# A change to a kernel

A Trainium2 kernel in Tile. Each change is traced through the code before it is run; then its result is given, and at the end why.

## The inputs

From the reference program:

~~~python
D_MODEL = 1024
BATCH = 1
SEQ = 1024
DEPTH = 2
HEAD_DIM = 64
N_FOX_HEADS = D_MODEL // (2 * HEAD_DIM)
N_RET_HEADS = D_MODEL // (2 * HEAD_DIM)
FOX_WIDTH = N_FOX_HEADS * HEAD_DIM
RET_WIDTH = N_RET_HEADS * HEAD_DIM
MIX_WIDTH = FOX_WIDTH + RET_WIDTH
D_FF = -(-8 * D_MODEL // (3 * 128)) * 128
CONV_WIDTH = 3
PLE_DIM = 256
Q_BLOCK = 128
RET_CHUNK = 128
ROPE_BASE = 10000.0
NORM_EPS = 1e-6
GN_EPS = 1e-5
IN_SIZES = (FOX_WIDTH, FOX_WIDTH, FOX_WIDTH, N_FOX_HEADS, RET_WIDTH, RET_WIDTH, RET_WIDTH, RET_WIDTH)
IN_WIDTH = sum(IN_SIZES)
SPLIT_POINTS = tuple(int(v) for v in np.cumsum(IN_SIZES)[:-1])
kernel_name = "hymba_fox_retnet_convffn_ple"
_drawn_inputs = setup_inputs
def setup_inputs(seed: int = 0) -> dict:
    key = jax.random.key(seed)
    ks = jax.random.split(key, 16)
    nrm = jax.random.normal
    f32 = jnp.float32
    return {
        'x': nrm(ks[0], (BATCH, SEQ, D_MODEL), f32),
        'p': nrm(ks[1], (DEPTH, BATCH, SEQ, PLE_DIM), f32),
        'attn_norm_w': 1.0 + 0.05 * nrm(ks[2], (DEPTH, D_MODEL), f32),
        'w_in': nrm(ks[3], (DEPTH, D_MODEL, IN_WIDTH), f32) * D_MODEL ** -0.5,
        'forget_bias': 2.0 + 0.1 * nrm(ks[4], (DEPTH, N_FOX_HEADS), f32),
        'w_out': nrm(ks[5], (DEPTH, MIX_WIDTH, D_MODEL), f32) * MIX_WIDTH ** -0.5,
        'ffn_norm_w': 1.0 + 0.05 * nrm(ks[6], (DEPTH, D_MODEL), f32),
        'w_up': nrm(ks[7], (DEPTH, D_MODEL, 2 * D_FF), f32) * D_MODEL ** -0.5,
        'conv_w': nrm(ks[8], (DEPTH, CONV_WIDTH, D_FF), f32) * CONV_WIDTH ** -0.5,
        'conv_b': 0.01 * nrm(ks[9], (DEPTH, D_FF), f32),
        'w_down': nrm(ks[10], (DEPTH, D_FF, D_MODEL), f32) * D_FF ** -0.5,
        'ple_norm_w': 1.0 + 0.05 * nrm(ks[11], (DEPTH, D_MODEL), f32),
        'w_ple_gate': nrm(ks[12], (DEPTH, D_MODEL, D_MODEL), f32) * D_MODEL ** -0.5,
        'w_ple_proj': nrm(ks[13], (DEPTH, PLE_DIM, D_MODEL), f32) * PLE_DIM ** -0.5,
        'final_norm_w': 1.0 + 0.05 * nrm(ks[14], (D_MODEL,), f32),
    }
def setup_inputs(seed=0):
    import zlib
    import numpy as np
    out = dict(_drawn_inputs(seed))
    spreads = {}
    factors = {'forget_bias': 87.504, 'conv_b': 8.0, 'ple_norm_w': 5.422}
    for name, (base, spread) in spreads.items():
        noise = np.random.default_rng([zlib.crc32(name.encode()), seed]).standard_normal(out[name].shape)
        drawn = base * np.exp(spread * noise) if base else spread * noise
        out[name] = __import__('jax').numpy.asarray(drawn.astype(out[name].dtype))
    for name, factor in factors.items():
        out[name] = (out[name] * factor).astype(out[name].dtype)
    return out
~~~

## The kernel

This version passes the check below.

~~~python
from contextlib import ExitStack
import numpy as np
import concourse.bass as bass
import concourse.tile as tile
from concourse import mybir
from concourse._compat import with_exitstack
F32 = mybir.dt.float32
F32R = mybir.dt.float32r
AF = mybir.ActivationFunctionType
ALU = mybir.AluOpType
AX = mybir.AxisListType
PSUM = bass.MemoryType.PSUM
DRAM = bass.MemoryType.DRAM
DEPTH = 2
D = 1024
T = 1024
P = 128
KC = D // P
NB = T // P
HD = 64
NH = 8
DFF = 2816
FC = DFF // P
PLE = 256
EPS = 1e-6
GN_EPS = 1e-5
BIG = 1e30
FVW = 264
PIECES = ((0,512),(512,512))
NW_ATTN, NW_FFN, NW_PLE, NW_FINAL = 0, 1, 2, 6
@with_exitstack
def trunk(ctx, tc, ap):
    nc = tc.nc
    const = ctx.enter_context(tc.tile_pool(name="const", bufs=1))
    sb = ctx.enter_context(tc.tile_pool(name="sb", bufs=1))
    ps = ctx.enter_context(tc.tile_pool(name="ps", bufs=1, space=PSUM))
    dr = ctx.enter_context(tc.tile_pool(name="dr", bufs=2, space=DRAM))
    BUFS = dict(st=6, tp=5, L=4, c=3, u=16, mh=9)
    def G(tag, name, dt=F32, shape=(P, T)):
        return sb.tile(list(shape), dt, name=name, tag=tag, bufs=BUFS[tag])
    def dpsum():
        return ps.tile([P, T], F32, name="d", tag="d", bufs=2)
    def spsum():
        return ps.tile([P, 512], F32, name="s", tag="s", bufs=4)
    def hb(name, dt=F32):
        return sb.tile([P, 512], dt, name=name, tag="hb", bufs=4)
    def small(name, shape, dt=F32, bufs=2):
        return sb.tile(list(shape), dt, name=name, tag=name, bufs=bufs)
    def cload(name, shape, src):
        t = const.tile(list(shape), F32, name=name)
        nc.sync.dma_start(t, src)
        return t
    def split(dst_hi, dst_lo, src, eng=None):
        nc.scalar.copy(dst_hi, src)
        (eng or nc.vector).tensor_tensor(dst_lo, src, dst_hi.bitcast(F32), op=ALU.subtract)
    def split_scaled(dst_hi, dst_lo, src, scale):
        nc.scalar.activation(dst_hi, src, AF.Copy, scale=scale)
        nc.vector.scalar_tensor_tensor(dst_lo, src, scale, dst_hi.bitcast(F32), op0=ALU.mult, op1=ALU.subtract)
    def load_w(src, kk, width, eng):
        raw = sb.tile([P, kk, width], F32, name="wr", tag="wr", bufs=2)
        nc.sync.dma_start(raw, src)
        hi = sb.tile([P, kk, width], F32R, name="wh", tag="wh", bufs=2)
        lo = sb.tile([P, kk, width], F32R, name="wl", tag="wl", bufs=2)
        split(hi, lo, raw, eng)
        return hi, lo
    def weight_order():
        V, G_ = nc.vector, nc.gpsimd
        for l in range(DEPTH):
            qk = lambda j: (ap["wqk"][l, j], KC, P, G_)
            tm = lambda j: [(ap["wtm"][l, j, i], 4, 256, G_) for i in range(2)]
            fv0 = [(ap["wfv"][l][i], 4, FVW, G_) for i in range(2)]
            yield from [qk(0), qk(4)] + fv0 + [qk(1), qk(5), qk(2), qk(6)] + tm(0) + [qk(3), qk(7)]
            yield from tm(1) + [qk(8), qk(12)] + tm(3) + [qk(9), qk(13), qk(10), qk(14)] + tm(2) + tm(4) + [qk(11), qk(15)]
            yield from [(ap["wproj"][l, i], 8, P, V) for i in range(2)]
            yield from [(ap["wout"][l, m], KC, P, V) for m in range(KC)]
            for kind, at in ffn_order:
                if kind == "up":
                    yield from [(ap["wup"][l, at], KC, P, V), (ap["wup"][l, FC + at], KC, P, V)]
                else:
                    rows = ap["wdown"][l, at[0] * P:(at[-1] + 1) * P, :].rearrange("(o p) n -> p o n", p=P)
                    cols = D // len(at)
                    yield from [(rows[:, :, i * cols:(i + 1) * cols], len(at), cols, V) for i in range(len(at))]
            for _ in range(len(PIECES) if l + 1 == DEPTH else 1):
                yield from [(ap["wgate"][l, m], KC, P, G_ if m % 2 else V) for m in range(KC)]
    groups = [[2 * g, 2 * g + 1] for g in range(FC // 2)]
    ffn_order = []
    for j in range(FC):
        ffn_order.append(("up", j))
        late = FC - 1 if j >= FC - 2 else j
        if late % 2 == 0 and j:
            ffn_order.append(("down", groups[j // 2 - 1]))
    ffn_order += [("down", g) for g in groups[-2:]]
    order = weight_order()
    ahead = []
    def fetch():
        for spec in order:
            ahead.append(load_w(*spec))
            return
    def weights():
        fetch()
        return ahead.pop(0)
    def mm_fm(outs, whi, wlo, xhi, xlo, start, stop):
        for x, s in ((xhi, start), (xlo, False)):
            for h in range(2):
                nc.tensor.matmul(outs[h], whi, x[:, h * 512:(h + 1) * 512], start=s, stop=False)
        for h in range(2):
            nc.tensor.matmul(outs[h], wlo, xhi[:, h * 512:(h + 1) * 512], start=False, stop=stop)
    def g_dense_fm(w, x, got, base=0, n=KC):
        d = dpsum()
        outs = [d[:, 0:512], d[:, 512:1024]]
        for k in range(n):
            mm_fm(outs, w[0][:, base + k, :], w[1][:, base + k, :], x[k][0], x[k][1], k == 0, k == n - 1)
            yield 1.3
        got.append(d)
    def dense_fm(w, x):
        got = []
        for _ in g_dense_fm(w, x, got):
            pass
        return got[0]
    def mm_tm(o, x, b, k, hi, lo, start, stop):
        tok = slice(b * P, (b + 1) * P)
        nc.tensor.matmul(o, x[k][0][:, tok], hi, start=start, stop=False)
        nc.tensor.matmul(o, x[k][0][:, tok], lo, start=False, stop=False)
        nc.tensor.matmul(o, x[k][1][:, tok], hi, start=False, stop=stop)
    def g_dense_tm(x, evac):
        ds = [dpsum(), dpsum()]
        for i in range(2):
            hi, lo = weights()
            for b in range(NB):
                o = ds[b // 4][:, (b % 4) * 256:(b % 4 + 1) * 256]
                for k in range(4):
                    mm_tm(o, x, b, 4 * i + k, hi[:, k, :], lo[:, k, :], i == 0 and k == 0 and b % 2 == 0, i == 1 and k == 3 and b % 2 == 1)
                if i == 1 and b % 2 == 1:
                    for bb in (b - 1, b):
                        evac(bb, ds[bb // 4][:, (bb % 4) * 256:(bb % 4 + 1) * 256])
                yield 1.3
    def dense_tm_wide(x, width, evac):
        w0 = weights()
        w1 = weights()
        for b in range(NB):
            if b % 2 == 0:
                d = dpsum()
            o = d[:, (b % 2) * 512:(b % 2) * 512 + width]
            for k in range(KC):
                hi, lo = (w0, w1)[k // 4]
                mm_tm(o, x, b, k, hi[:, k % 4, :], lo[:, k % 4, :], k == 0, k == KC - 1)
            evac(b, o)
    class Stats:
        def __init__(self, width=T):
            self.ssq = None
            self.n = 0
            self.width = width
        def add(self, h, room):
            if self.ssq is None:
                self.ssq = G("c", "ssq", F32, (P, self.width))
            at = 0
            for t in room:
                n = t.shape[-1]
                c = slice(at, at + n)
                at += n
                if self.n == 0:
                    nc.scalar.activation(self.ssq[:, c], h[:, c], AF.Square)
                else:
                    nc.scalar.activation(t, h[:, c], AF.Square)
                    nc.vector.tensor_tensor(self.ssq[:, c], self.ssq[:, c], t, op=ALU.add)
            self.n += 1
        def finish(self, tag="rb"):
            nb = self.width // P
            s = spsum()
            for b in range(nb):
                nc.tensor.matmul(s[:, b:b + 1], self.ssq[:, b * P:(b + 1) * P], ones[:, 0:1], start=True, stop=True)
            rc = small("rc", [P, NB])
            nc.vector.tensor_scalar(rc[:, 0:nb], s[:, 0:nb], 1.0 / D, EPS, op0=ALU.mult, op1=ALU.add)
            nc.gpsimd.tensor_tensor(rc[:, 0:nb], rc[:, 0:nb], mhalf[:, 0:nb], op=ALU.pow)
            rb = sb.tile([P, T], F32, name="rb", tag="rb", bufs=1) if tag == "rb" else hb(tag)
            for at in range(0, nb, 4):
                w = min(4, nb - at)
                s = spsum()
                for j in range(w):
                    nc.tensor.matmul(s[:, j * P:(j + 1) * P], rc[:, at + j:at + j + 1].to_broadcast([P, P]), ident, start=True, stop=True)
                nc.scalar.copy(rb[:, at * P:(at + w) * P], s[:, 0:w * P])
            return rc, rb
    def make_u(h, scale):
        hi, lo = G("u", "uh", F32R), G("u", "ul", F32R)
        split_scaled(hi, lo, h, scale)
        return hi, lo
    nw = cload("nw", [P, 7, KC], ap["nw"])
    fetch()
    x_raw = []
    for k in range(KC):
        if k == 2:
            fetch()
        t = G("mh", "x")
        nc.sync.dma_start(t, ap["xT"][k])
        x_raw.append(t)
    ident = cload("ident", [P, P], ap["ident"])
    upper = cload("upper", [P, P], ap["upper"])
    maskf = hb("maskf")
    nc.sync.dma_start(maskf[:, 0:P], ap["mask"])
    fbias = const.tile([P, DEPTH, NH], F32, name="fbias")
    nc.sync.dma_start(fbias, ap["fbias"].unsqueeze(0).to_broadcast([P, DEPTH, NH]))
    convp = cload("convp", [P, DEPTH, FC, 4], ap["conv"])
    ones = const.tile([P, P], F32, name="ones")
    nc.gpsimd.memset(ones, 1.0)
    mhalf = const.tile([P, 16], F32, name="mhalf")
    nc.gpsimd.memset(mhalf, -0.5)
    def forget_rows(flog):
        n = NB * NH
        room = hb("fr")
        e, den, z, acc, lf2, tot2, cum = (room[:, i * n:(i + 1) * n] for i in range(7))
        x = flog.rearrange("p b h -> p (b h)")
        nc.vector.tensor_scalar(e, x, -1.0, None, op0=ALU.mult)
        nc.vector.tensor_tensor(e, e, x, op=ALU.min)
        nc.scalar.activation(e, e, AF.Exp)
        nc.vector.tensor_scalar(den, e, 2.0, None, op0=ALU.add)
        nc.vector.reciprocal(den, den)
        nc.vector.tensor_tensor(e, e, den, op=ALU.mult)
        nc.vector.tensor_tensor(z, e, e, op=ALU.mult)
        terms = [2.0 / (2 * i + 1) for i in range(9)]
        nc.vector.tensor_scalar(acc, z, terms[8], terms[7], op0=ALU.mult, op1=ALU.add)
        for i in range(6, -1, -1):
            nc.vector.tensor_tensor(acc, acc, z, op=ALU.mult)
            nc.vector.tensor_scalar(acc, acc, terms[i], None, op0=ALU.add)
        nc.vector.tensor_tensor(acc, acc, e, op=ALU.mult)
        nc.vector.scalar_tensor_tensor(lf2.rearrange("p (h b) -> p h b", h=NH), flog.rearrange("p b h -> p h b"), 0.0,
                                       acc.rearrange("p (b h) -> p h b", h=NH), op0=ALU.min, op1=ALU.subtract)
        s = spsum()
        nc.tensor.matmul(s[:, 0:n], upper, lf2, start=True, stop=True)
        nc.tensor.matmul(s[:, 128:128 + n], ones, lf2, start=True, stop=True)
        tot = tot2.rearrange("p (h b) -> p h b", h=NH)
        nc.vector.memset(tot[:, :, 0:1], 0.0)
        t3 = s[:, 128:128 + n].rearrange("p (h b) -> p h b", b=NB)
        for b in range(1, NB):
            nc.vector.tensor_tensor(tot[:, :, b:b + 1], tot[:, :, b - 1:b], t3[:, :, b - 1:b], op=ALU.add)
        nc.vector.tensor_tensor(cum, s[:, 0:n], tot2, op=ALU.add)
        s2 = spsum()
        nc.tensor.transpose(s2[0:n, 0:P], cum, ident)
        rows = small("f_r", [n, P], bufs=1)
        nc.scalar.copy(rows, s2[0:n, 0:P])
        scratch = dr.tile([NH, NB * P], F32, name="cum_rows")
        nc.sync.dma_start(scratch.rearrange("h (b t) -> (h b) t", t=P), rows)
        return scratch
    def stack_pair(qd, kd, rb):
        q = G("tp", "qs")
        nc.vector.scalar_tensor_tensor(q, qd, -(HD ** -0.5), rb, op0=ALU.mult, op1=ALU.mult)
        qh, ql = G("tp", "qh", F32R), G("tp", "ql", F32R)
        split(qh, ql, q, nc.gpsimd)
        k = G("tp", "ks")
        nc.vector.tensor_tensor(k, kd, rb, op=ALU.mult)
        kh, kl = G("tp", "kh", F32R), G("tp", "kl", F32R)
        split(kh, kl, k, nc.gpsimd)
        out = []
        halves = (slice(0, HD), slice(HD, P))
        for h in range(2):
            qq, ka, kb = G("st", "qq", F32R), G("st", "ka", F32R), G("st", "kb", F32R)
            own, oth = halves[h], halves[1 - h]
            for dst, src in ((qq[own], qh[own]), (qq[oth], ql[own]), (ka[own], kh[own]), (ka[oth], kh[own]),
                             (kb[own], kl[own]), (kb[oth], kl[own])):
                nc.sync.dma_start(dst.bitcast(F32), src.bitcast(F32))
            out.append((qq, ka, kb))
        return out
    def fox_scores(L, i, qq, ka, kb, yb):
        n = (i + 1) * P
        mn = small("mn", [P, 2], bufs=6)
        qs = slice(i * P, (i + 1) * P)
        ng = (n + 511) // 512
        for g in range(ng):
            lo, hi = g * 512, min(n, (g + 1) * 512)
            s = spsum()
            w = hi - lo
            last = hi == n
            nc.tensor.matmul(s[:, 0:w], qq[:, qs], ka[:, lo:hi], start=True, stop=False)
            nc.tensor.matmul(s[:, 0:w], qq[:, qs], kb[:, lo:hi], start=False, stop=not last)
            if last:
                nc.tensor.matmul(s[:, w - P:w], identr, maskr, start=False, stop=True)
            nc.vector.tensor_tensor_reduce(
                out=L[:, lo:hi], in0=s[:, 0:w], in1=yb[:, lo:hi], scale=1.0,
                scalar=3e38 if g == 0 else mn[:, 0:1], op0=ALU.add, op1=ALU.min, accum_out=mn[:, g:g + 1])
        sm = small("fsum", [P, 1], bufs=6)
        nc.scalar.activation(L[:, 0:n], L[:, 0:n], AF.Exp, scale=-1.0, bias=mn[:, ng - 1:ng], accum_out=sm)
        nc.vector.reciprocal(sm, sm)
        if i % 2 == 0:
            nc.scalar.activation(L[:, 0:n], L[:, 0:n], AF.Copy, scale=sm)
        else:
            nc.vector.tensor_scalar(L[:, 0:n], L[:, 0:n], sm, None, op0=ALU.mult)
    class FoxStep:
        def __init__(self, h, r, ops, yb, vst, mixed):
            self.h, self.r, self.ops, self.yb, self.vst, self.mixed = h, r, ops, yb, vst, mixed
            self.room = 1 if r < 2 else 2
            self.probs = None
            self.av = None
        def scores(self, q):
            i = 2 * self.r + q
            if q == 0:
                t = [G("L", "L") for _ in range(self.room)]
                if self.room == 1:
                    n = (i + 1) * P
                    self.probs = [t[0][:, 0:n], t[0][:, n:2 * n + P]]
                else:
                    self.probs = t
            fox_scores(self.probs[q], i, *self.ops, self.yb)
            return 0.25 + (i + 1) * 0.108
        def turn(self, kp):
            s = spsum()
            w = 512 if kp < self.r else 384
            for q in range(2):
                for kk in range(2):
                    kb = 2 * kp + kk
                    p = self.probs[q][:, kb * P:(kb + 1) * P] if kb <= 2 * self.r + q else None
                    if kb == 2 * self.r + 1:
                        if q == 1:
                            nc.tensor.transpose(s[:, 256:384], p, ident)
                    else:
                        nc.tensor.transpose(s[:, kk * 256 + q * P:kk * 256 + (q + 1) * P], p, ident)
            hi, lo = hb("pth", F32R), hb("ptl", F32R)
            nc.scalar.copy(hi[:, 0:w], s[:, 0:w])
            nc.vector.tensor_tensor(lo[:, 0:w], s[:, 0:w], hi[:, 0:w].bitcast(F32), op=ALU.subtract)
            return hi, lo
        def values(self, kp, pts):
            if kp == 0:
                self.av = spsum()
            av, vst, r, h = self.av, self.vst, self.r, self.h
            for kk in range(2):
                kb = 2 * kp + kk
                for n, pt in enumerate(pts):
                    if kb == 2 * r + 1:
                        nc.tensor.matmul(av[:, P:256], vst[:, kb, :], pt[:, 256:384], start=False, stop=n == 1)
                    else:
                        nc.tensor.matmul(av[:, 0:256], vst[:, kb, :], pt[:, kk * 256:(kk + 1) * 256],
                                         start=kb == 0 and n == 0, stop=False)
            if kp == r:
                own = slice(h * HD, (h + 1) * HD)
                oth = slice((1 - h) * HD, (2 - h) * HD)
                tmp = small("avt", [P, 256], bufs=1)
                nc.scalar.copy(tmp[own], av[oth, 0:256])
                nc.vector.tensor_tensor(self.mixed[own, r * 256:(r + 1) * 256], av[own, 0:256], tmp[own], op=ALU.add)
    def g_fox_pair(ops, vst, scratch, pair, mixed):
        steps = []
        for h in range(2):
            yb = G("c", "yb")
            nc.sync.dma_start(yb, scratch[2 * pair + h:2 * pair + h + 1, :].to_broadcast([P, T]))
            steps += [FoxStep(h, r, ops[h], yb, vst[h], mixed) for r in range(4)]
        todo = [(st, q) for st in steps for q in range(2)]
        free = BUFS["L"]
        lag = None
        for n, st in enumerate(steps):
            for kp in range(st.r + 1):
                while todo:
                    nx, q = todo[0]
                    ahead_by = steps.index(nx) - n
                    if ahead_by > 2 or (q == 0 and free < nx.room) or (ahead_by > 0 and kp * 2 + 2 < q + ahead_by):
                        break
                    todo.pop(0)
                    free -= nx.room if q == 0 else 0
                    yield nx.scores(q)
                    if ahead_by > 0:
                        break
                pts = st.turn(kp)
                yield 0.46
                if lag is not None:
                    lag[0].values(*lag[1:])
                    yield 0.44
                lag = (st, kp, pts)
            free += st.room
        lag[0].values(*lag[1:])
        yield 0.44
    def rope(d, cs, sn, dec, out):
        sw = G("tp", "sw")
        for a, b in ((0, 32), (32, 0), (64, 96), (96, 64)):
            nc.scalar.copy(sw[a:a + 32, :], d[b:b + 32, :])
        nc.vector.tensor_tensor(out, d, cs, op=ALU.mult)
        nc.vector.tensor_tensor(sw, sw, sn, op=ALU.mult)
        nc.vector.tensor_tensor(out, out, sw, op=ALU.add)
        o3 = out.rearrange("p (c i) -> p c i", i=P)
        nc.vector.tensor_tensor(o3, o3, dec.unsqueeze(1).to_broadcast([P, NB, P]), op=ALU.mult)
    def g_retention(dec, qn, kn, v, rg, mixed, tail):
        kz = [G("L", "kz0"), G("L", "kz1")]
        for h in range(2):
            r0, z0 = h * HD, (1 - h) * HD
            nc.gpsimd.memset(kz[h][z0:z0 + HD, :], 0.0)
            nc.scalar.copy(kz[h][r0:r0 + HD, :], kn[r0:r0 + HD, :])
        kt = G("tp", "kt")
        for g in range(2):
            s = spsum()
            for j in range(4):
                c = 4 * g + j
                nc.tensor.transpose(s[:, j * P:(j + 1) * P], kn[:, c * P:(c + 1) * P], ident)
            nc.scalar.copy(kt[:, g * 512:(g + 1) * 512], s)
            yield 0.46
        state = [None]
        sms = []
        y = None
        lag = 2
        def chunk(c):
            cs = slice(c * P, (c + 1) * P)
            sc = spsum()
            for h in range(2):
                nc.tensor.matmul(sc[:, h * P:(h + 1) * P], kz[h][:, cs], qn[:, cs], start=True, stop=True)
            if c < NB - 1:
                nc.tensor.matmul(sc[:, 256:384], kt[:, cs], v[:, c, :], start=True, stop=True)
                new = small("state", [P, P], bufs=4)
                if state[-1] is None:
                    nc.vector.tensor_tensor(new, sc[:, 256:384], dec[:, 2, :], op=ALU.mult)
                else:
                    nc.vector.tensor_tensor(new, sc[:, 256:384], state[-1], op=ALU.add)
                    nc.vector.tensor_tensor(new, new, dec[:, 2, :], op=ALU.mult)
                state.append(new)
            sm = small("sm", [P, 2, P], bufs=3)
            nc.vector.tensor_tensor(sm, sc[:, 0:256].rearrange("p (h i) -> p h i", h=2),
                                    upper.unsqueeze(1).to_broadcast([P, 2, P]), op=ALU.mult)
            sms.append(sm)
        def inner(c):
            nonlocal y
            if c % 4 == 0:
                y = spsum()
            yc = y[:, c % 4 * P:(c % 4 + 1) * P]
            if c:
                nc.tensor.matmul(yc, qn[:, c * P:(c + 1) * P], state[c], start=True, stop=False)
            for h in range(2):
                hs = slice(h * HD, (h + 1) * HD)
                nc.tensor.matmul(yc[:, hs], sms[c][:, h, :], v[:, c, hs], start=c == 0 and h == 0, stop=h == 1)
            if c % 4 == 3:
                tail.append(group_norm(c // 4, y))
        def group_norm(g, y):
            y3 = y.rearrange("p (g e) -> p g e", e=HD)
            mean = small("gmean", [P, 8])
            nc.vector.tensor_reduce(mean, y3, axis=AX.X, op=ALU.add)
            nc.vector.tensor_scalar(mean, mean, 1.0 / HD, None, op0=ALU.mult)
            yn = hb("yn")
            yn3 = yn.rearrange("p (g e) -> p g e", e=HD)
            nc.vector.tensor_tensor(yn3, y3, mean.unsqueeze(2).to_broadcast([P, 8, HD]), op=ALU.subtract)
            sq = hb("ysq")
            nc.scalar.activation(sq, yn, AF.Square)
            var = small("gvar", [P, 8])
            nc.vector.tensor_reduce(var, sq.rearrange("p (g e) -> p g e", e=HD), axis=AX.X, op=ALU.add)
            nc.vector.tensor_scalar(var, var, 1.0 / HD, GN_EPS, op0=ALU.mult, op1=ALU.add)
            nc.gpsimd.tensor_tensor(var, var, mhalf[:, 0:8], op=ALU.pow)
            nc.vector.tensor_tensor(yn3, yn3, var.unsqueeze(2).to_broadcast([P, 8, HD]), op=ALU.mult)
            nc.vector.tensor_tensor(yn, yn, rg[:, 4 * g:4 * g + 4, :].rearrange("p c e -> p (c e)"), op=ALU.mult)
            def turn():
                s = spsum()
                for j in range(4):
                    nc.tensor.transpose(s[:, j * P:(j + 1) * P], yn[:, j * P:(j + 1) * P], ident)
                nc.scalar.copy(mixed[:, g * 512:(g + 1) * 512], s)
            return turn
        for c in range(NB + lag):
            if c < NB:
                chunk(c)
                yield 0.68
            if c in (1, 6) and tail:
                tail.pop(0)()
                yield 0.46
            if c >= lag:
                inner(c - lag)
                yield 0.66
    stats = Stats()
    u = []
    for k in range(KC):
        u.append(make_u(x_raw[k], nw[:, 2 * NW_ATTN, k:k + 1]))
    for k in range(KC):
        stats.add(x_raw[k], [x_raw[k]])
    identr = const.tile([P, P], F32R, name="identr")
    nc.scalar.copy(identr, ident)
    maskr = const.tile([P, P], F32R, name="maskr")
    nc.scalar.copy(maskr, maskf[:, 0:P])
    h = None
    h_dram = ap["xT"]
    for l in range(DEPTH):
        mixed = [None] * 8
        flog = small("flog", [P, NB, NH], bufs=1)
        def evac_v(b, s):
            for i in range(4):
                o = (i % 2) * HD
                nc.scalar.activation(vst[i][:, b, o:o + HD], s[:, i * HD:(i + 1) * HD], AF.Copy, scale=rc[:, b:b + 1])
                nc.vector.scalar_tensor_tensor(
                    vst[i][:, b, HD - o:2 * HD - o], s[:, i * HD:(i + 1) * HD], rc[:, b:b + 1],
                    vst[i][:, b, o:o + HD].bitcast(F32), op0=ALU.mult, op1=ALU.subtract)
        def evac_vf(b, s):
            evac_v(b, s)
            nc.vector.scalar_tensor_tensor(flog[:, b, :], s[:, 256:264], rc[:, b:b + 1], fbias[:, l, :],
                                           op0=ALU.mult, op1=ALU.add)
        def g_chunk(use):
            got = []
            yield from g_dense_fm(weights(), u, got)
            use(got[0])
        def g_fox_in(pair):
            got = []
            yield from g_chunk(got.append)
            yield from g_chunk(got.append)
            fox_ops[pair] = stack_pair(*got, rb)
        def g_fox_v():
            vst[0:4] = [G("mh", "vst", F32R, (P, NB, P)) for _ in range(4)]
            yield from g_dense_tm(u, evac_v)
        def g_ret_in(pair):
            if pair == 0:
                cs, sn = G("c", "cs"), G("c", "sn")
                nc.sync.dma_start(cs, ap["cos"])
                nc.sync.dma_start(sn, ap["sin"])
                nc.vector.tensor_tensor(cs, cs, rb, op=ALU.mult)
                nc.vector.tensor_tensor(sn, sn, rb, op=ALU.mult)
                ret_tab[0:2] = [cs, sn]
            dec = small("dec", [P, 3, P])
            nc.sync.dma_start(dec, ap["dec"][pair])
            ops = [dec]
            for i in range(2):
                t = G("tp", "qn" if i == 0 else "kn")
                yield from g_chunk(lambda d: rope(d, *ret_tab, dec[:, i, :], t))
                ops.append(t)
            ret_ops[pair] = ops
        def g_ret_v(tag, kind):
            dst = [G(tag, kind, F32, (P, NB, P)) for _ in range(2)]
            def evac(b, s):
                for i in range(2):
                    nc.scalar.activation(dst[i][:, b, :], s[:, i * P:(i + 1) * P], AF.Copy, scale=rc[:, b:b + 1])
            yield from g_dense_tm(u, evac)
            if kind == "rg":
                for i in range(2):
                    nc.scalar.activation(dst[i], dst[i], AF.Silu)
            ret_v[kind] = ret_v.get(kind, []) + dst
        def g_embed():
            pr = []
            for k in range(2):
                raw = sb.tile([P, 1, T], F32, name="wr", tag="wr", bufs=2)
                nc.sync.dma_start(raw[:, 0, :], ap["pT"][l, k])
                hi, lo = G("st", "ph", F32R), G("st", "pl", F32R)
                split(hi, lo, raw[:, 0, :])
                pr.append((hi, lo))
            for m in range(KC):
                if m % 4 == 0:
                    w = weights()
                got = []
                yield from g_dense_fm(w, pr, got, 2 * (m % 4), 2)
                t = G("L", "ppt")
                nc.scalar.copy(t, got[0])
                nc.sync.dma_start(pp[m], t)
        def weave(att, dense, t_att, t_dense):
            at = dt = 0.0
            while att is not None or dense is not None:
                if dense is None or (att is not None and at / t_att <= dt / t_dense):
                    step = next(att, None)
                    if step is None:
                        att = None
                    else:
                        at += step
                else:
                    step = next(dense, None)
                    if step is None:
                        dense = None
                    else:
                        dt += step
        def chain(*parts):
            for p in parts:
                yield from p
        def fox(pair):
            mixed[pair] = G("mh", "mixed")
            p2 = 2 * (pair % 2)
            return g_fox_pair(fox_ops[pair], vst[p2:p2 + 2], scratch, pair, mixed[pair])
        def ret(pair):
            mixed[4 + pair] = G("mh", "mixed")
            return g_retention(*ret_ops[pair], ret_v["rv"][pair], ret_v["rg"][pair], mixed[4 + pair], tail)
        fox_ops, ret_ops, ret_v, ret_tab, vst, tail = {}, {}, {}, [], [None] * 4, []
        pp = dr.tile([KC, P, T], F32, name="pp")
        qd = dense_fm(weights(), u)
        rc, rb = stats.finish()
        kd = dense_fm(weights(), u)
        fox_ops[0] = stack_pair(qd, kd, rb)
        vst[0:4] = [G("mh", "vst", F32R, (P, NB, P)) for _ in range(4)]
        dense_tm_wide(u, FVW, evac_vf)
        scratch = forget_rows(flog)
        TF, TR = 27.0, 12.5
        CH, TM = 10.4, 20.8
        weave(fox(0), g_fox_in(1), TF, 2 * CH)
        weave(fox(1), chain(g_fox_in(2), g_fox_v()), TF, 2 * CH + TM)
        weave(fox(2), g_fox_in(3), TF, 2 * CH)
        weave(fox(3), chain(g_ret_v("mh", "rv"), g_ret_in(0), g_ret_v("mh", "rg")), TF, 2 * CH + 2 * TM)
        weave(ret(0), g_ret_in(1), TR, 2 * CH)
        weave(ret(1), chain(g_ret_in(2), g_ret_v("st", "rv"), g_ret_v("st", "rg")), TR, 2 * CH + 2 * TM)
        weave(ret(2), g_ret_in(3), TR, 2 * CH)
        weave(ret(3), g_embed(), TR, 2 * CH)
        while tail:
            tail.pop(0)()
        room = [("L", "L"), ("tp", "tp"), ("tp", "c"), ("st", "st"), ("st", "st"), ("st", "st"), ("L", "L"), ("tp", "tp")]
        mx = []
        for c in range(8):
            mx.append((G(room[c][0], "mxh", F32R), G(room[c][1], "mxl", F32R)))
            split(*mx[c], mixed[c])
        h = []
        for m in range(KC):
            h.append(G("mh", "h"))
            nc.sync.dma_start(h[m], h_dram[m])
        stats = Stats()
        u2 = []
        for m in range(KC):
            d = dense_fm(weights(), mx)
            nc.vector.tensor_tensor(h[m], d, h[m], op=ALU.add)
            u2.append(make_u(h[m], nw[:, 2 * NW_FFN + l, m:m + 1]))
            stats.add(h[m], [d])
        u = u2
        rb = None
        def up(j):
            nonlocal rb
            ad = dense_fm(weights(), u)
            if rb is None:
                _, rb = stats.finish()
            a = G("L", "a", F32, (P, T + 2))
            nc.gpsimd.memset(a[:, 0:2], 0.0)
            nc.vector.tensor_tensor(a[:, 2:], ad, rb, op=ALU.mult)
            gd = dense_fm(weights(), u)
            c = G("L", "conv")
            cw = convp[:, l, j, :]
            nc.scalar.activation(c, a[:, 2:], AF.Identity, scale=cw[:, 2:3], bias=cw[:, 3:4])
            nc.vector.scalar_tensor_tensor(c, a[:, 1:T + 1], cw[:, 1:2], c, op0=ALU.mult, op1=ALU.add)
            nc.vector.scalar_tensor_tensor(c, a[:, 0:T], cw[:, 0:1], c, op0=ALU.mult, op1=ALU.add)
            nc.scalar.activation(c, c, AF.Gelu)
            z = G("L", "z")
            nc.vector.tensor_tensor(z, gd, rb, op=ALU.mult)
            nc.vector.tensor_tensor(z, z, c, op=ALU.mult)
            tag = "tp" if j == FC - 1 else "st"
            zh, zl = G(tag, "zh", F32R), G(tag, "zl", F32R)
            split(zh, zl, z)
            return zh, zl
        def down(zs, last):
            n = len(zs)
            for m in range(KC):
                if m % (KC // n) == 0:
                    w = weights()
                mc = slice(m % (KC // n) * P, (m % (KC // n) + 1) * P)
                outs = [spsum(), spsum()]
                for k in range(n):
                    mm_fm(outs, w[0][:, k, mc], w[1][:, k, mc], zs[k][0], zs[k][1], k == 0, k == n - 1)
                for i in range(2):
                    hs = h[m][:, i * 512:(i + 1) * 512]
                    nc.vector.tensor_tensor(hs, outs[i], hs, op=ALU.add)
                if last:
                    u2.append(make_u(h[m], nw[:, 2 * NW_PLE + l, m:m + 1]))
        z = {}
        u2 = []
        for kind, at in ffn_order:
            if kind == "up":
                z[at] = up(at)
            else:
                down([z.pop(j) for j in at], at is groups[-1])
        stats = Stats()
        for m in range(KC):
            stats.add(h[m], [G("L", "hsq")])
        u = u2
        if l + 1 < DEPTH:
            nstats = Stats()
            h_dram = dr.tile([KC, P, T], F32, name="hd")
            for m in range(KC):
                pt = G("tp", "ppt")
                nc.sync.dma_start(pt, pp[m])
                d = dense_fm(weights(), u)
                if m == 0:
                    _, rb = stats.finish()
                sg = G("L", "sg")
                nc.vector.tensor_tensor(sg, d, rb, op=ALU.mult)
                nc.scalar.activation(sg, sg, AF.Sigmoid)
                nc.vector.tensor_tensor(sg, sg, pt, op=ALU.mult)
                nc.vector.tensor_tensor(h[m], h[m], sg, op=ALU.add)
                nstats.add(h[m], [sg])
                nc.sync.dma_start(h_dram[m], h[m])
            stats = nstats
            u = [make_u(h[m], nw[:, 2 * NW_ATTN + l + 1, m:m + 1]) for m in range(KC)]
    def final_norm(pstats, t):
        _, frb = pstats.finish("frb")
        n = t.stop - t.start
        for m in range(KC):
            o = G("st", "o", F32, (P, n))
            nc.vector.scalar_tensor_tensor(o, h[m][:, t], nw[:, NW_FINAL, m:m + 1], frb[:, 0:n], op0=ALU.mult, op1=ALU.mult)
            nc.sync.dma_start(ap["out"][m][:, t], o)
    rest = None
    for at, n in PIECES:
        t = slice(at, at + n)
        pstats = Stats(n)
        for m in range(KC):
            pt = G("tp", "ppt", F32, (P, n))
            nc.sync.dma_start(pt, pp[m][:, t])
            whi, wlo = weights()
            s = (dpsum() if m % 2 else spsum())[:, 0:n]
            for k in range(KC):
                nc.tensor.matmul(s, whi[:, k, :], u[k][0][:, t], start=k == 0, stop=False)
                nc.tensor.matmul(s, whi[:, k, :], u[k][1][:, t], start=False, stop=False)
                nc.tensor.matmul(s, wlo[:, k, :], u[k][0][:, t], start=False, stop=k == KC - 1)
            if m == 3 and rest is not None:
                final_norm(*rest)
                rest = None
            if at == 0 and m == 0:
                _, rb = stats.finish()
            sg = G("L", "sg", F32, (P, n))
            nc.vector.tensor_tensor(sg, s, rb[:, t], op=ALU.mult)
            nc.scalar.activation(sg, sg, AF.Sigmoid)
            nc.vector.tensor_tensor(sg, sg, pt, op=ALU.mult)
            hp = h[m][:, t]
            nc.vector.tensor_tensor(hp, hp, sg, op=ALU.add)
            pstats.add(hp, [sg])
        rest = (pstats, t)
    final_norm(*rest)
def _tables():
    f = np.float32
    inv = f(10000.0) ** (-np.arange(0, HD, 2, dtype=f) / f(HD))
    ang = np.arange(T, dtype=f)[:, None] * inv[None, :]
    c, s = np.cos(ang).T.astype(f), np.sin(ang).T.astype(f)
    cos = np.concatenate([c] * 4, 0)
    sin = np.concatenate([-s, s, -s, s], 0)
    lg = np.log1p(-np.exp2(-5.0 - np.arange(NH)))
    i = np.arange(P)
    qd = np.exp(lg[:, None] * (i + 1.0))
    kd = np.exp(-lg[:, None] * (i + 1.0)) * HD ** -0.5
    gd = np.exp(lg * P)
    rows = lambda a: np.repeat(a.reshape(4, 2, 1, -1), HD, 2).reshape(4, P, -1)
    blk = np.kron(np.eye(2), np.ones((HD, HD)))
    g = rows(np.repeat(gd[:, None], P, 1)) * blk
    tt = np.arange(P)
    upper = (tt[None, :] >= tt[:, None])
    mask = np.where(tt[None, :] > tt[:, None], BIG, 0.0)
    out = dict(cos=cos, sin=sin, dec=np.stack([rows(qd), rows(kd), g], 2), ident=np.eye(P), upper=upper, mask=mask)
    return {k: np.ascontiguousarray(v, dtype=f) for k, v in out.items()}
def _cols(w):
    L, K, M = w.shape
    return w.reshape(L, K // P, P, M // P, P).transpose(0, 3, 2, 1, 4)
def _units(w):
    L, K, M = w.shape
    return w.reshape(L, 2, 4, P, M).transpose(0, 1, 3, 2, 4)
def kernel(**inputs):
    import concourse.bacc as bacc
    from concourse.bass_utils import run_bass_kernel_spmd
    a = {k: np.asarray(v) for k, v in inputs.items()}
    w_in = a["w_in"]
    fq, fk, fv, fl, rq, rk, rv, rg = np.split(w_in, [512, 1024, 1536, 1544, 2056, 2568, 3080], axis=2)
    cp = lambda v: v.reshape(v.shape[0], KC, P).transpose(2, 0, 1)
    nw = np.concatenate([cp(a["attn_norm_w"]), cp(a["ffn_norm_w"]), cp(a["ple_norm_w"]), cp(a["final_norm_w"][None])], 1)
    conv = np.concatenate([a["conv_w"], a["conv_b"][:, None]], 1).reshape(DEPTH, 4, FC, P).transpose(3, 0, 2, 1)
    arrays = dict(
        xT=a["x"].reshape(T, D).T.reshape(KC, P, T),
        pT=a["p"].reshape(DEPTH, T, PLE).transpose(0, 2, 1).reshape(DEPTH, 2, P, T),
        wqk=np.concatenate([_cols(w) for w in (fq, fk, rq, rk)], 1),
        wfv=_units(np.concatenate([fv[:, :, :256], fl], 2)),
        wtm=np.stack([_units(w) for w in (fv[:, :, 256:], rv[:, :, :256], rv[:, :, 256:], rg[:, :, :256], rg[:, :, 256:])], 1),
        wout=_cols(a["w_out"]),
        wup=_cols(a["w_up"]),
        wgate=_cols(a["w_ple_gate"]),
        wdown=a["w_down"],
        wproj=_cols(a["w_ple_proj"]).reshape(DEPTH, 2, 4, P, 2, P).transpose(0, 1, 3, 2, 4, 5).reshape(DEPTH, 2, P, 8, P),
        nw=nw,
        conv=conv,
        fbias=a["forget_bias"],
        **_tables(),
    )
    arrays = {k: np.ascontiguousarray(v) for k, v in arrays.items()}
    nc = bacc.Bacc("TRN2", target_bir_lowering=False, num_devices=1, dynamic_dma_scratch_size=1024)
    ap = {n: nc.dram_tensor(f"in_{n}_dram", v.shape, mybir.dt.from_np(v.dtype), kind="ExternalInput").ap() for n, v in arrays.items()}
    ap["out"] = nc.dram_tensor("out_0_dram", [KC, P, T], F32, kind="ExternalOutput").ap()
    with tile.TileContext(nc) as tc:
        trunk(tc, ap)
    r = run_bass_kernel_spmd(nc, [{f"in_{n}_dram": v for n, v in arrays.items()}], core_ids=[0])
    o = r.results[0]["out_0_dram"]
    return np.ascontiguousarray(o.reshape(D, T).T).reshape(1, T, D)
~~~

## The check

Each version is built for the chip and then run in the instruction-level simulator with its race detector on. The run must end, and the outputs must be finite and agree with the reference within bounds. A version can fail by a data race, a semaphore race, a deadlock, NaN or inf, wrong values, a read of memory that it has not written, or a refusal by the build. The simulator fills memory that was never written with NaN and refuses most reads of bytes that still belong to an earlier tile. Tile gives a tile its slot at its first write; tiles of one tag take their slots in the order in which the code first writes them, while other ready work may be reordered; a deadlock over slots is found when the kernel is built. The race detector takes semaphore waits and drains, with what follows from them, as order. Queue order serves between TensorE's matmuls and transposes, except in the row-tile case below; on another engine it does not order a compute instruction's write after an earlier compute instruction's read, whatever the distance. It also counts as data races, when nothing orders them, two engines on one PSUM bank and 32-partition quadrant, reads included; two matmuls from different row tiles of one tiling mode into one bank and quadrant; and two Pool instructions in which different Q7 cores both read or both write the same 16 partitions, the cores being counted from each operand's start partition. A wait on an engine's compute instruction covers its earlier compute instructions. Most reads of SBUF or PSUM bytes last written under another tensor's name are refused, padding included.

## Change 1, to the kernel above

~~~diff
--- before.py
+++ after.py
@@ -26,6 +26,8 @@
 GN_EPS = 1e-5
 BIG = 1e30
 FVW = 264
+DENSE = ("fi1", "fi2", "fv1", "fi3", "rv0", "ri0", "rg0", "ri1", "rv1", "ri2", "rg1", "ri3", "em0")
+SPANS = ((6, 42), (42, 83), (83, 122), (122, 160), (160, 185), (185, 215), (230, 250), (252, 270))
 PIECES = ((0,512),(512,512))
 NW_ATTN, NW_FFN, NW_PLE, NW_FINAL = 0, 1, 2, 6
 @with_exitstack
@@ -69,9 +71,12 @@
             qk = lambda j: (ap["wqk"][l, j], KC, P, G_)
             tm = lambda j: [(ap["wtm"][l, j, i], 4, 256, G_) for i in range(2)]
             fv0 = [(ap["wfv"][l][i], 4, FVW, G_) for i in range(2)]
-            yield from [qk(0), qk(4)] + fv0 + [qk(1), qk(5), qk(2), qk(6)] + tm(0) + [qk(3), qk(7)]
-            yield from tm(1) + [qk(8), qk(12)] + tm(3) + [qk(9), qk(13), qk(10), qk(14)] + tm(2) + tm(4) + [qk(11), qk(15)]
-            yield from [(ap["wproj"][l, i], 8, P, V) for i in range(2)]
+            specs = {"fi": lambda i: [qk(i), qk(4 + i)], "fv": lambda i: tm(0), "ri": lambda i: [qk(8 + i), qk(12 + i)],
+                     "rv": lambda i: tm(1 + i), "rg": lambda i: tm(3 + i),
+                     "em": lambda i: [(ap["wproj"][l, j], 8, P, V) for j in range(2)]}
+            yield from specs["fi"](0) + fv0
+            for d in DENSE:
+                yield from specs[d[:2]](int(d[2]))
             yield from [(ap["wout"][l, m], KC, P, V) for m in range(KC)]
             for kind, at in ffn_order:
                 if kind == "up":
@@ -533,21 +538,25 @@
                 t = G("L", "ppt")
                 nc.scalar.copy(t, got[0])
                 nc.sync.dma_start(pp[m], t)
-        def weave(att, dense, t_att, t_dense):
-            at = dt = 0.0
-            while att is not None or dense is not None:
-                if dense is None or (att is not None and at / t_att <= dt / t_dense):
-                    step = next(att, None)
+        def weave(dense, units):
+            pos, n, now, done = 0.0, 0, None, 0.0
+            while dense is not None or n < len(units):
+                start, end, time, make = units[n] if n < len(units) else (1e9, 2e9, 1.0, None)
+                if dense is None or (pos >= start and done / time <= (pos - start) / (end - start)):
+                    if now is None:
+                        now = make()
+                    step = next(now, None)
                     if step is None:
-                        att = None
+                        now, done = None, 0.0
+                        n += 1
                     else:
-                        at += step
+                        done += step
                 else:
                     step = next(dense, None)
                     if step is None:
                         dense = None
                     else:
-                        dt += step
+                        pos += step
         def chain(*parts):
             for p in parts:
                 yield from p
@@ -567,16 +576,12 @@
         vst[0:4] = [G("mh", "vst", F32R, (P, NB, P)) for _ in range(4)]
         dense_tm_wide(u, FVW, evac_vf)
         scratch = forget_rows(flog)
-        TF, TR = 27.0, 12.5
-        CH, TM = 10.4, 20.8
-        weave(fox(0), g_fox_in(1), TF, 2 * CH)
-        weave(fox(1), chain(g_fox_in(2), g_fox_v()), TF, 2 * CH + TM)
-        weave(fox(2), g_fox_in(3), TF, 2 * CH)
-        weave(fox(3), chain(g_ret_v("mh", "rv"), g_ret_in(0), g_ret_v("mh", "rg")), TF, 2 * CH + 2 * TM)
-        weave(ret(0), g_ret_in(1), TR, 2 * CH)
-        weave(ret(1), chain(g_ret_in(2), g_ret_v("st", "rv"), g_ret_v("st", "rg")), TR, 2 * CH + 2 * TM)
-        weave(ret(2), g_ret_in(3), TR, 2 * CH)
-        weave(ret(3), g_embed(), TR, 2 * CH)
+        makers = {"fi": lambda i: g_fox_in(i), "fv": lambda i: g_fox_v(), "ri": lambda i: g_ret_in(i),
+                  "rv": lambda i: g_ret_v(("mh", "st")[i], "rv"), "rg": lambda i: g_ret_v(("mh", "st")[i], "rg"),
+                  "em": lambda i: g_embed()}
+        units = [(a, e, 27.0, lambda i=i: fox(i)) for i, (a, e) in enumerate(SPANS[:4])]
+        units += [(a, e, 12.5, lambda i=i: ret(i)) for i, (a, e) in enumerate(SPANS[4:])]
+        weave(chain(*(makers[d[:2]](int(d[2])) for d in DENSE)), units)
         while tail:
             tail.pop(0)()
         room = [("L", "L"), ("tp", "tp"), ("tp", "c"), ("st", "st"), ("st", "st"), ("st", "st"), ("L", "L"), ("tp", "tp")]
~~~

### Trace

1. The diff, hunk by hunk.
   - Constants: `DENSE` (13 dense jobs in a row) and `SPANS` (8 start/end positions). No buffers are touched.
   - `weight_order`: the weight specs now follow `DENSE`. This touches the `wr`/`wh`/`wl` fetch order.
   - `weave`: one dense generator plus a list of units, each created by `now = make()` only when it first gets a turn.
   - Call site: eight `weave` calls become one. `fox(i)` and `ret(i)` move into lambdas. This touches when `mixed`, `vst`, `fox_ops`, `ret_ops` and `ret_v` are looked up, and the write order of tags `mh`, `c` and `tp`.

2. Weight order against consumption.
   - Before the chain, the code consumes qk(0), qk(4) and two `fv0` units. `specs["fi"](0) + fv0` yields exactly those.
   - `fi` i consumes two chunks, qk(i) and qk(4+i). `ri` consumes qk(8+i) and qk(12+i).
   - `fv`, `rv` and `rg` each consume two `tm` units. The indices are 0 for fv, 1+i for rv and 3+i for rg, matching the `wtm` stack (fv, rv, rv, rg, rg).
   - `em` consumes two `wproj` units, at m = 0 and m = 4.
   - Both sides walk the same `DENSE`, so weights and consumers stay paired. This closes.

3. Dense positions.
   - `g_dense_fm` with n=8 yields 8 × 1.3 = 10.4, so each fi or ri job is 20.8.
   - `g_dense_tm` yields 2 × 8 × 1.3 = 20.8. `g_embed` yields 8 × 2 × 1.3 = 20.8.
   - Job ends: fi1 20.8, fi2 41.6, fv1 62.4, fi3 83.2, rv0 104, ri0 124.8, rg0 145.6, ri1 166.4, rv1 187.2, ri2 208, rg1 228.8, ri3 249.6, em0 270.4.
   - A job's tail after its last yield (for example `stack_pair`) runs on the next `next(dense, None)`. That same call also enters the next job.

4. Cost of fox(0).
   - Scores per head: 8 × 0.25 + 36 × 0.108 = 5.888, so two heads cost 11.776.
   - There are 20 turns at 0.46 = 9.2 and 20 values at 0.44 = 8.8. The total is 29.776.
   - The unit ends on a turn where 29.776/27 ≤ (pos − 6)/36, so pos ≥ 45.7. The grid of 1.3 gives 46.8.
   - fox(1) is therefore made at pos = 46.8. Even without that overrun it needs `pos >= start` with start 42, and the first grid point at or past 42 is 42.9, since 41.6 is below it.

5. Question: which `vst` does fox(1) then see?
   - `fox` evaluates `vst[p2:p2 + 2]` when called, with p2 = 2 for pair 1.
   - At pos = 41.6, fi2 has made its last yield. The next dense call finishes `stack_pair` for pair 2 and enters `g_fox_v`.
   - The first statement there is `vst[0:4] = [G("mh", "vst", F32R, (P, NB, P)) for _ in range(4)]`. One dense step follows, and pos becomes 42.9.
   - The list is replaced in place before pos can reach 42. At pos 46.8 `vst[2:4]` holds two new tiles, meant for heads 6 and 7, instead of the `dense_tm_wide` tiles for heads 2 and 3.
   - Before the change, `fox(1)` was an argument of its own `weave`. It sliced `vst` before `g_fox_v` ran at all.
   - fox(0) is unaffected: it was made at pos 6.5, and its slice is a separate list.

6. When are the new tiles written, and when does fox(1) read them?
   - Writes: `evac` runs only on `if i == 1 and b % 2 == 1`. The first such trip is i=1, b=1, the tenth step of the job, issued at pos 41.6 + 9 × 1.3 = 53.3. It writes blocks 0 and 1 only.
   - Reads: fox(1) yields scores 0.358, 0.466 and 0.574, turn 0.46, scores 0.682 and 0.79, then turn 0.46, for a total of 3.79. The next step calls `lag[0].values` for r=0, kp=0.
   - That step needs 3.79/27 ≤ (pos − 42)/41, so pos ≥ 47.8, which the grid puts at 48.1.
   - At pos 48.1 the code issues `nc.tensor.matmul(av[:, 0:256], vst[:, kb, :], pt[...])` with kb=0 on a tile without any write so far. The first write is four dense steps later in the code.
   - Dependencies are recorded in code order, so nothing can make that matmul wait for the later evacuation. The read is of a tile that was never written, and slots come only at first write.

7. Could this end elsewhere?
   - If the read were satisfied by later data, the heads would be wrong (6 and 7 for 2 and 3). The value fault lies behind the read fault.
   - A slot cycle over `mh`: mixed[0] and four old vst tiles make five live, mixed[1] makes six, and the four new vst tiles make ten against 9 slots. The old vst[2:4] now have no reader after their evacuation, so two slots free at once. No slot shortage follows from that count.
   - How the builder treats a tile read before its first write is not in the printed lines.

8. Remaining units, briefly.
   - fox(2) starts at 83 or later; the new vst[0:2] are complete by 62.4 and fi2 by 41.6. fox(3) starts at 122 or later, with fi3 done at 83.2.
   - ret(0) starts at 160 or later, with ri0 at 124.8 and rg0 at 145.6. ret(1) starts at 185 or later, with ri1 at 166.4.
   - ret(2) needs `ret_v["rg"][2]`, appended on the call after pos 228.8. That call takes pos to 230.1, the first point at or past 230.
   - ret(3) at 252 follows ri3, whose tail runs by 250.9. These lookups close.

9. Tag `c` has 3 slots.
   - ri0 now starts at 104, while fox(2) holds its two `yb` tiles, so `cs` takes the third slot. `sn` then waits for the first `yb`, whose readers are score steps that need nothing from rope.
   - The two `yb` of fox(3) then share one slot in turn, which is a stall and not a cycle in the lines traced.

10. Weighing. The lazily made fox(1) picks up the replaced `vst` list on every schedule, because the positions are fixed at trace time. Its first value matmuls come before any write of those tiles. The forecast is a read of unwritten memory in layer 0. A build-time refusal or slot stall over the same read is the next possibility, with wrong heads behind it.

Verdict before the run: it reads memory that it has not written, or goes out of bounds (chance of passing: 3 in 100).

### Result

The version read memory that it had not written, or went out of bounds.

~~~text
RuntimeError: Attempt to read data for sbuf tensor vst_1394 (id: 208) accessed memory that's potentially conflicting with
  - x_94 (line 42, id: 20)
~~~

## Trying a fix

Steps 5 and 6 found this fault: vst_1394 is a replacement `mh` tile that fox(1) reads before its evacuation, and x_94 is an earlier `mh` tile's data. Keeping all eight heads' tiles separately in `vst` repairs it, while `fox_ops` lookup stays lazy.

~~~diff
--- before.py
+++ after.py
@@ -475,10 +475,10 @@
         flog = small("flog", [P, NB, NH], bufs=1)
         def evac_v(b, s):
-            for i in range(4):
+            for i, v in enumerate(vst[-4:]):
                 o = (i % 2) * HD
-                nc.scalar.activation(vst[i][:, b, o:o + HD], s[:, i * HD:(i + 1) * HD], AF.Copy, scale=rc[:, b:b + 1])
+                nc.scalar.activation(v[:, b, o:o + HD], s[:, i * HD:(i + 1) * HD], AF.Copy, scale=rc[:, b:b + 1])
                 nc.vector.scalar_tensor_tensor(
-                    vst[i][:, b, HD - o:2 * HD - o], s[:, i * HD:(i + 1) * HD], rc[:, b:b + 1],
-                    vst[i][:, b, o:o + HD].bitcast(F32), op0=ALU.mult, op1=ALU.subtract)
+                    v[:, b, HD - o:2 * HD - o], s[:, i * HD:(i + 1) * HD], rc[:, b:b + 1],
+                    v[:, b, o:o + HD].bitcast(F32), op0=ALU.mult, op1=ALU.subtract)
         def evac_vf(b, s):
             evac_v(b, s)
@@ -495,5 +495,5 @@
             fox_ops[pair] = stack_pair(*got, rb)
         def g_fox_v():
-            vst[0:4] = [G("mh", "vst", F32R, (P, NB, P)) for _ in range(4)]
+            vst[4:8] = [G("mh", "vst", F32R, (P, NB, P)) for _ in range(4)]
             yield from g_dense_tm(u, evac_v)
         def g_ret_in(pair):
@@ -563,5 +563,5 @@
         def fox(pair):
             mixed[pair] = G("mh", "mixed")
-            p2 = 2 * (pair % 2)
+            p2 = 2 * pair
             return g_fox_pair(fox_ops[pair], vst[p2:p2 + 2], scratch, pair, mixed[pair])
         def ret(pair):
~~~

Pair 1 now reads `vst[2:4]` from `dense_tm_wide`; pairs 2 and 3 read `vst[4:8]`, written by position 62.4. The risk is slots: near position 136.5 four `mixed`, two `vst`, two rv and two rg tiles want ten of nine `mh` slots. The tenth waits for head 6, whose work needs no `d` PSUM. Similar waits on `st`, `tp` and `c` look acyclic, but a hidden deadlock remains possible. Chance of passing: 77 in 100.

The patched version passed the check.

The pass confirms that separate entries for the eight heads remove the refused read, and that the `mh`, `st`, `tp` and `c` waits weighed in the forecast close no deadlock at the build; the version was not run on a chip. The patch cures the fault, adds no order beyond data and slots, and keeps the change whole. Its three hunks ran only together.

## Why change 1 failed

Deciding rule, from the code: a list slice is fixed when it is evaluated, and a lazily made unit evaluates it late. Before the change, `fox(1)` was an argument to its own `weave`, so its slice was taken before `g_fox_v` ran.

The fault is real on a chip: no earlier write of that tile exists to wait for, so the matmul would use stale bytes as values (not run).

The trace in hindsight. Step 5 decided it, with step 6 giving the order.

The count in step 6 goes by position: the calls made at 48.1, 49.4, 50.7 and 52.0 write nothing, and the call made at 53.3, four steps of 1.3 later, does.

Step 7 left the builder's treatment open; the result settles that the build accepted the read and the simulator refused it. The other-heads fault of step 7 lies in the same slice; the patched version removes it too.

To carry over. When eagerly evaluated arguments become lazily made units, check each shared list, dict or outer name they look up for a change, in place or by rebinding, that can run between the old evaluation point and the new one.
